# A change to a kernel

A Trainium2 kernel in Tile for eight cores. Each change is traced through the code before it is run; then its result is given, and at the end why.

## The inputs

From the reference program:

~~~python
D_MODEL = 1024
BATCH = 1
SEQ = 1024
DEPTH = 1
GRID_W = 64
CTX_LEN = 256
HEAD_DIM = 64
N_Q_HEADS = 8
N_KV_HEADS = 2
Q_PER_KV = N_Q_HEADS // N_KV_HEADS
ATTN_WIDTH = N_Q_HEADS * HEAD_DIM
KV_WIDTH = N_KV_HEADS * HEAD_DIM
WINDOW = 128
BLOCK = 128
ROPE_BASE = 10000.0
ROPE_PAIRS = HEAD_DIM // 4
CONV_WIDTH = D_MODEL // 2
CONV_K = 3
PEER_HEADS = 8
PEER_KEY_DIM = 256
PEER_N_KEYS = 128
PEER_N_EXPERTS = PEER_N_KEYS * PEER_N_KEYS
PEER_TOPK = 16
PEER_CHUNK = 128
N_MOD = 6
EPS = 1e-6
NEG_INF = -1e30
PROJ_SIZES = (ATTN_WIDTH, KV_WIDTH, KV_WIDTH, CONV_WIDTH, CONV_WIDTH, CONV_WIDTH, D_MODEL, D_MODEL)
PROJ_WIDTH = sum(PROJ_SIZES)
PROJ_SPLITS = tuple(int(s) for s in np.cumsum(PROJ_SIZES)[:-1])
KV_START = ATTN_WIDTH
KV_END = ATTN_WIDTH + 2 * KV_WIDTH
kernel_name = "hybrid_swa_shortconv_peer_dit_layer"
_drawn_inputs = setup_float32
def setup_float32(seed: int = 0) -> dict:
    key = jax.random.key(0)
    ks = jax.random.split(key, 19)
    def nrm(k, shape, s):
        return jax.random.normal(k, shape, jnp.float32) * s
    return {
        "x": nrm(ks[0], (BATCH, SEQ, D_MODEL), 1.0),
        "c": nrm(ks[1], (BATCH, D_MODEL), 1.0),
        "ctx": nrm(ks[2], (BATCH, CTX_LEN, D_MODEL), 1.0),
        "c_ctx": nrm(ks[3], (D_MODEL,), 1.0),
        "w_mod": nrm(ks[4], (DEPTH, D_MODEL, N_MOD * D_MODEL), D_MODEL ** -0.5),
        "b_mod": nrm(ks[5], (DEPTH, N_MOD * D_MODEL), 0.02),
        "norm1_g": 1.0 + nrm(ks[6], (DEPTH, D_MODEL), 0.02),
        "norm2_g": 1.0 + nrm(ks[7], (DEPTH, D_MODEL), 0.02),
        "w_in": nrm(ks[8], (DEPTH, D_MODEL, PROJ_WIDTH), D_MODEL ** -0.5),
        "attn_sink": nrm(ks[9], (DEPTH, N_Q_HEADS), 1.0),
        "conv_w": nrm(ks[10], (DEPTH, CONV_K, CONV_WIDTH), CONV_K ** -0.5),
        "w_attn_out": nrm(ks[11], (DEPTH, ATTN_WIDTH, D_MODEL), ATTN_WIDTH ** -0.5),
        "w_conv_out": nrm(ks[12], (DEPTH, CONV_WIDTH, D_MODEL), CONV_WIDTH ** -0.5),
        "w_mix_out": nrm(ks[13], (DEPTH, D_MODEL, D_MODEL), D_MODEL ** -0.5),
        "peer_w_q": nrm(ks[14], (DEPTH, D_MODEL, PEER_HEADS * PEER_KEY_DIM), D_MODEL ** -0.5),
        "peer_sub_keys": nrm(ks[15], (DEPTH, PEER_HEADS, 2, PEER_N_KEYS, PEER_KEY_DIM // 2),
                             (PEER_KEY_DIM // 2) ** -0.5),
        "peer_u": nrm(ks[16], (DEPTH, PEER_N_EXPERTS, D_MODEL), D_MODEL ** -0.5),
        "peer_v": nrm(ks[17], (DEPTH, PEER_N_EXPERTS, D_MODEL), 0.5),
        "final_g": 1.0 + nrm(ks[18], (D_MODEL,), 0.02),
    }
def setup_float32(seed=0):
    import zlib
    import numpy as np
    out = dict(_drawn_inputs(seed))
    spreads = {}
    factors = {'attn_sink': 8.0, 'final_g': 2.917}
    for name, (base, spread) in spreads.items():
        noise = np.random.default_rng([zlib.crc32(name.encode()), seed]).standard_normal(out[name].shape)
        drawn = base * np.exp(spread * noise) if base else spread * noise
        out[name] = jnp.asarray(drawn.astype(out[name].dtype))
    for name, factor in factors.items():
        out[name] = (out[name] * factor).astype(out[name].dtype)
    return out
def setup_inputs():
    return {k: jnp.asarray(v).astype(jnp.bfloat16) for k, v in setup_float32(0).items()}
~~~

## The kernel

This version passes the check below. Parts that the changes do not touch are left out, as marked.

~~~python
import numpy as np
import ml_dtypes
import concourse.bass as bass
from concourse import mybir
F32 = mybir.dt.float32
BF = mybir.dt.bfloat16
I32 = mybir.dt.int32
U32 = mybir.dt.uint32
ALU = mybir.AluOpType
ACT = mybir.ActivationFunctionType
AX = mybir.AxisListType
RG = [list(range(8))]
NEG = -1.0e30
def input_shard_spec():
    A = ("core_a", "core_b", "hbm")
    return {
        "w_mod": (None, None, A),
        "peer_v": (None, A, None),
    }
def _tables():
    pos = np.arange(-128, 1152)
    row = np.floor_divide(pos, 64).astype(np.float32)
# ... lines 23 to 26 left out
    for p in range(128):
        d = p % 64
        base = row if d < 32 else col
        dd = d % 32
        ang = base * inv[dd % 16]
        cos[p] = np.cos(ang)
        sin[p] = np.sin(ang) * (-1.0 if dd < 16 else 1.0)
    tab = np.zeros((8, 128, 384 * 3 + 256 + 2), np.float32)
    a = np.arange(128)
# ... lines 36 to 58 left out
def kernel(tc, ins, outs):
    nc = tc.nc
    pid = nc.sync.partition_id()
    V, S, G, T = nc.vector, nc.scalar, nc.gpsimd, nc.tensor
# ... lines 63 to 65 left out
    idf_d = nc.inline_tensor(np.concatenate([np.eye(128), np.ones((128, 128))], 1).astype(np.float32), name="idf_d")
    last = {}
    def coll(dst, src, **kw):
        with tc.collective(replica_groups=RG, shared_outs=[dst], sems=1) as cc:
            (r,) = cc.sems
            inc = cc.remote_dma_broadcast_einops(dst, src, remote_sem=r, **kw)
            last["wait"] = cc.wait_inc(r, inc, acquire=[dst])
    x_d, w_in = ins["x"][0], ins["w_in"][0]
    with tc.sbuf_pool(name="P0", bufs=1) as P0:
        cst = P0.tile([128, 644], BF, name="cst")
        idf = P0.tile([128, 256], F32, name="idf")
        ident, perm, ones = cst[:, 0:128], cst[:, 128:256], cst[:, 256:384]
        vT = P0.tile([128, 92], F32, name="vT")
        modC = P0.tile([128, 48], F32, name="modC")
        a2 = P0.tile([128, 8], F32, name="a2")
        x2T = P0.tile([128, 8, 128], F32, name="x2T")
        h2o = P0.tile([128, 8, 128], BF, name="h2o")
        nhalf = P0.tile([128, 8], F32, name="nhalf")
        iox = P0.tile([128, 128, 16], BF, name="iox")
        ioi = P0.tile([128, 512], I32, name="ioi")
# ... lines 86 to 88 left out
        wqkv_xb = P0.tile([128, 16384], BF, tag="T1", name="wqkv_xb")
# ... lines 90 to 92 left out
        wc_wqp = P0.tile([128, 16384], BF, tag="wqv", name="wc_wqp")
        wc = [wc_wqp[:, 4096 * i:4096 * i + 4096].rearrange("p (k c) -> p k c", k=8) for i in range(3)]
        wqp = wc_wqp[:, 12288:16384].rearrange("p (k r g d) -> p k r g d", k=8, r=4, g=2)
        t14 = [P0.tile([128, 512], F32, tag=f"ur{i}", name=f"t{i}") for i in range(4)]
        ld = nc.sync.dma_start
        sl_ = nc.scalar.dma_start
        with tc.sbuf_pool(name="S1", bufs=1) as S1, tc.psum_pool(name="PS1", bufs=2) as PS1:
            def bk(name, tag, shape=(128, 512), dt=F32):
                return PS1.tile(list(shape), dt, tag=tag, bufs=1 if tag in ("tr", "op") else 2, name=name)
            hT = S1.tile([128, 8, 640], BF, name="hT")
            wao = S1.tile([128, 4, 1024], BF, name="wao")
            wco = S1.tile([128, 4, 1024], BF, name="wco")
            wga = S1.tile([128, 8, 1024], BF, name="wga")
            wgv = S1.tile([128, 8, 1024], BF, name="wgv")
            wm = S1.tile([128, 8, 768], BF, tag="mix", name="wm")
            xn = S1.tile([128, 5, 1024], BF, tag="xn", name="xn")
            tab = S1.tile([128, 1410], BF, name="tab")
            vecs = S1.tile([128, 128], BF, name="vecs")
            sinkb = S1.tile([128, 8], BF, name="sinkb")
            cvec = S1.tile([16, 128], BF, name="cvec")
            ld(out=cvec[0:8, :], in_=ins["c"][0].rearrange("(a b) -> a b", b=128))
            sl_(out=cvec[8:16, :], in_=ins["c_ctx"][:].rearrange("(a b) -> a b", b=128))
            ld(out=xb[:, 1, :], in_=x_d[bass.ds(pid * 128, 128), :])
            sl_(out=cst[:], in_=cst_d[:, :])
            ld(out=xb[:, 0, :], in_=x_d[bass.ds(((pid + 7) % 8) * 128, 128), :])
            ld(out=xb[:, 2, :], in_=x_d[bass.ds(((pid + 1) % 8) * 128, 128), :])
            wmv = ins["w_mod"][0].rearrange("(k p) c -> p k c", p=128)
            for q in range(4):
                ld(out=wm[:, 2 * q:2 * q + 2, :], in_=wmv[:, 2 * q:2 * q + 2, :])
            ld(out=xb[:, 3:5, :], in_=ins["ctx"][0].rearrange("(b p) d -> p b d", p=128))
            sl_(out=vecs[0:48, :], in_=ins["b_mod"][0].rearrange("(a b) -> a b", b=128))
            sl_(out=vecs[48:56, :], in_=ins["norm1_g"][0].rearrange("(a b) -> a b", b=128))
            sl_(out=vecs[56:64, :], in_=ins["norm2_g"][0].rearrange("(a b) -> a b", b=128))
            sl_(out=vecs[76:84, :], in_=ins["final_g"][:].rearrange("(a b) -> a b", b=128))
            sl_(out=vecs[64:76, :], in_=ins["conv_w"][0].rearrange("j (a b) -> (j a) b", b=128))
            wv = w_in.rearrange("(k p) c -> p k c", p=128)
            for q in range(2):
                ld(out=wqkv[:, 2 * q:2 * q + 2, :], in_=wv[:, 2 * q:2 * q + 2, 0:768])
            ss = S1.tile([128, 5], F32, name="ss")
            var = S1.tile([128, 5], F32, name="var")
            rst = S1.tile([128, 5], F32, name="rst")
            junk = S1.tile([128, 1024], BF, tag="junk", name="junk")
            junk2 = S1.tile([128, 1024], BF, tag="junk2", name="junk2")
            def square(b, on_act):
                if on_act:
                    S.activation(junk[:], xb[:, b, :], ACT.Square, accum_out=ss[:, b:b + 1])
                else:
                    V.tensor_tensor_reduce(out=junk2[:], in0=xb[:, b, :], in1=xb[:, b, :], scale=1.0, scalar=0.0,
                                           op0=ALU.mult, op1=ALU.add, accum_out=ss[:, b:b + 1])
            def rstd(b0, b1):
                V.tensor_scalar(var[:, b0:b1], ss[:, b0:b1], 1.0 / 1024, 1e-6, op0=ALU.mult, op1=ALU.add)
                G.tensor_tensor(rst[:, b0:b1], var[:, b0:b1], nhalf[:, b0:b1], op=ALU.pow)
            tpc = bk("tpc", "p", (128, 16), BF)
            T.transpose(tpc[:], cvec[:], ident[0:16, 0:16])
            cT_ = S1.tile([128, 16], F32, name="cT_")
            V.tensor_copy(cT_[:], tpc[:])
            th = S1.tile([128, 16], F32, name="th")
            S.activation(th[:], cT_[:], ACT.Tanh, scale=0.5)
            sf = S1.tile([128, 16], F32, name="sf")
            V.scalar_tensor_tensor(sf[:], th[:], 1.0, cT_[:], op0=ALU.add, op1=ALU.mult)
            sil = S1.tile([128, 2, 8], BF, name="sil")
# ... lines 154 to 160 left out
            def tblock(b, tag):
                tp = bk(f"tp{b}", tag, (128, 8, 128), BF)
                for k in range(8):
                    T.transpose(tp[:, k, :], xn[:, b, 128 * k:128 * k + 128], ident)
                return tp
            xTr = S1.tile([128, 8, 128], BF, name="xTr")
# ... lines 167 to 184 left out
            ms = S1.tile([128, 12], F32, name="ms")
            V.tensor_copy(ms[:], pm[:])
            mr = S1.tile([128, 8, 12], F32, name="mr")
# ... lines 188 to 191 left out
            ld(out=tab[:], in_=tab_d[bass.ds(pid, 1)].rearrange("a p f -> (a p) f"))
            ld(out=sinkb[:], in_=ins["attn_sink"][0][None, :].to_broadcast([128, 8]))
            for j, c0 in ((1, 1280), (2, 1792), (0, 768)):
                for q in range(2):
                    ld(out=wc[j][:, 4 * q:4 * q + 4, :], in_=wv[:, 4 * q:4 * q + 4, c0:c0 + 512])
            ld(out=idf[:], in_=idf_d[:, :])
            for q in range(4):
                for (w, c0) in ((wga, 2304), (wgv, 3328)):
                    ld(out=w[:, :, 256 * q:256 * q + 256], in_=wv[:, :, c0 + 256 * q:c0 + 256 * q + 256])
            ld(out=wco[:], in_=ins["w_conv_out"][0].rearrange("(k p) c -> p k c", p=128))
            ld(out=wao[:], in_=ins["w_attn_out"][0].rearrange("(k p) c -> p k c", p=128))
            wmix = S1.tile([128, 8, 1024], BF, tag="mix", name="wmix")
            mixv = ins["w_mix_out"][0].rearrange("(k p) c -> p k c", p=128)
            for q in range(4):
                ld(out=wmix[:, :, 256 * q:256 * q + 256], in_=mixv[:, :, 256 * q:256 * q + 256])
# ... lines 207 to 212 left out
            for g in range(2):
                for kh in range(2):
                    V.tensor_copy(wqp[:, 4 * kh:4 * kh + 4, :, g, :],
                                  wqkv[:, 4 * kh:4 * kh + 4, 256 * g:256 * g + 256].rearrange(
                                      "p k (r d) -> p k r d", r=4)) if kh == 0 else None
            mrv = mr[:].rearrange("p r (m two) -> p (r m) two", two=2)
            V.tensor_tensor(modC[:], mrv[:, :, 0], vT[:, 0:48], op=ALU.add)
            modX = S1.tile([128, 16], F32, name="modX")
            V.tensor_tensor(modX[:], mrv[:, 0:16, 1], vT[:, 0:16], op=ALU.add)
            a1 = S1.tile([128, 8], F32, name="a1")
            a1x = S1.tile([128, 8], F32, name="a1x")
            g1h = S1.tile([128, 8], F32, name="g1h")
            V.scalar_tensor_tensor(a1[:], modC[:, 8:16], 1.0, vT[:, 48:56], op0=ALU.add, op1=ALU.mult)
            V.scalar_tensor_tensor(a1x[:], modX[:, 8:16], 1.0, vT[:, 48:56], op0=ALU.add, op1=ALU.mult)
            for k in range(8):
                V.tensor_scalar(hT[:, k, 0:384], xnT[:, k, 0:384], a1[:, k:k + 1], modC[:, k:k + 1],
                                op0=ALU.mult, op1=ALU.add)
                S.activation(hT[:, k, 384:640], xnT[:, k, 384:640], ACT.Identity,
                             scale=a1x[:, k:k + 1], bias=modX[:, k:k + 1])
            for g in range(2):
                V.tensor_copy(wqp[:, 4:8, :, g, :],
# ... lines 234 to 247 left out
            KT = S1.tile([128, 640], BF, name="KT")
            qT = S1.tile([128, 512], BF, name="qT")
            kb = S1.tile([128, 384], BF, name="kb")
            qb = S1.tile([128, 512], BF, name="qb")
            S.copy(kb[:], kp)
            S.activation(qb[:], qp, ACT.Copy, scale=0.125)
            S.copy(KT[:, 384:640], kc)
            ksw = bk("ksw", "p", (128, 384))
# ... lines 256 to 270 left out
            Vg = S1.tile([128, 5, 128], BF, name="Vg")
# ... lines 272 to 277 left out
            z = S1.tile([128, 4, 130], F32, name="z")
            cv = S1.tile([128, 4, 128], F32, name="cv")
            cT = S1.tile([128, 4, 128], BF, name="cT")
            tgs, cvb = {}, {}
            def conv_in(c2, j):
                def run():
# ... lines 284 to 289 left out
                    if j == 1:
                        gcs = cvb["g"] = S1.tile([128, 2, 130], F32, tag="gcs", name=f"gcs{c2}")
                        S.copy(gcs[:], pt[:, :, 0:130])
                    else:
# ... lines 294 to 297 left out
                        for c in (2 * c2, 2 * c2 + 1):
                            CE = V
# ... lines 300 to 305 left out
            def conv_b(c2):
                def run():
                    pb = bk(f"pb{c2}", "p", (128, 2, 128))
                    for e in range(2):
                        c = 2 * c2 + e
                        for k in range(8):
                            T.matmul(pb[:, e, :], wc[0][:, k, 128 * c:128 * c + 128], hT[:, k, 128:256],
                                     start=(k == 0), stop=(k == 7))
                    V.tensor_tensor(cT[:, 2 * c2:2 * c2 + 2], pb[:], cv[:, 2 * c2:2 * c2 + 2], op=ALU.mult)
                return run
            def gate(q, nm):
                def run():
                    w = wga if nm == "a" else wgv
                    pgt = bk(f"pgt{nm}{q}", "p", (128, 2, 128))
                    for e in range(2):
                        c = 2 * q + e
                        for k in range(8):
                            T.matmul(pgt[:, e, :], w[:, k, 128 * c:128 * c + 128], hT[:, k, 128:256],
                                     start=(k == 0), stop=(k == 7))
                    if nm not in tgs:
                        tgs[nm] = S1.tile([128, 8, 128], BF, name=f"tg{nm}")
                    S.activation(tgs[nm][:, 2 * q:2 * q + 2, :], pgt[:], ACT.Tanh, scale=0.5)
                return run
            fill = [conv_in(0, 1), conv_in(0, 2), conv_in(1, 1), conv_in(1, 2), conv_b(0), conv_b(1)]
            fill += [gate(q, nm) for nm in ("a", "v") for q in range(4)]
            mx = S1.tile([128, 8], F32, name="mx")
            ngm = S1.tile([128, 8], F32, name="ngm")
            acc = S1.tile([128, 8], F32, name="acc")
            es = S1.tile([128, 8], F32, name="es")
            den = S1.tile([128, 8], F32, name="den")
            at = S1.tile([128, 8, 64], BF, name="at")
            sc_, Pt, PTt, opb = {}, {}, {}, {}
            PP = S1.tile([128, 6, 640], BF, tag="xn", name="PP")
            def scores(h):
                g, r = h // 4, h % 4
                sc = sc_[h] = bk(f"sc{h}", "s", (128, 1024))
                ql = qT[64 * g:64 * g + 64, 128 * r:128 * r + 128]
                T.matmul(sc[:, 0:384], ql, KT[64 * g:64 * g + 64, 0:384], start=True, stop=False)
                T.matmul(sc[:, 0:384], ident, tab[:, 768:1152], start=False, stop=True)
                T.matmul(sc[:, 384:512], ql, KT[64 * g:64 * g + 64, 384:512], start=True, stop=True)
                T.matmul(sc[:, 512:640], ql, KT[64 * g:64 * g + 64, 512:640], start=True, stop=True)
                V.tensor_reduce(mx[:, h:h + 1], sc[:, 0:640], axis=AX.X, op=ALU.max)
                V.tensor_scalar(ngm[:, h:h + 1], mx[:, h:h + 1], sinkb[:, h:h + 1], -1.0, op0=ALU.max, op1=ALU.mult)
                P = Pt[h] = PP[:, h % 3, :]
                S.activation(P, sc[:, 0:640], ACT.Exp, bias=ngm[:, h:h + 1], accum_out=acc[:, h:h + 1])
            def probsT(h):
                tr = bk(f"tr{h}", "tr", (128, 5, 128), BF)
                for kt in range(5):
                    T.transpose(tr[:, kt, :], Pt[h][:, 128 * kt:128 * kt + 128], ident)
                PT = PTt[h] = PP[:, 3 + h % 3, :].rearrange("p (a b) -> p a b", a=5)
                if h % 2:
                    S.copy(PT, tr[:])
                else:
                    V.tensor_copy(PT, tr[:])
            def pv(h):
# ... lines 361 to 384 left out
            def branch(q, nm):
                w, src, tt = (wao, atT, tgs["a"]) if nm == "a" else (wco, cT, tgs["v"])
                py = bk(f"py{nm}{q}", "p", (128, 4, 128))
                for e in range(4):
                    c = 4 * q + e
                    for k in range(4):
                        T.matmul(py[:, e, :], w[:, k, 128 * c:128 * c + 128], src[:, k, :],
                                 start=(k == 0), stop=(k == 3))
                t5 = t14[(nm == "v") * 2 + q][:]
                V.scalar_tensor_tensor(t5, tt[:, 4 * q:4 * q + 4].rearrange("p a t -> p (a t)"), 1.0,
                                       py[:].rearrange("p a t -> p (a t)"), op0=ALU.add, op1=ALU.mult)
                tms[nm, q] = t5
            mg = S1.tile([128, 8, 128], BF, name="mg")
            def merge(q):
                V.tensor_tensor(mg[:, 4 * q:4 * q + 4, :].rearrange("p a t -> p (a t)"), tms["a", q], tms["v", q],
                                op=ALU.add)
# ... lines 401 to 406 left out
            atT = S1.tile([128, 4, 128], BF, name="atT")
# ... lines 408 to 418 left out
            UT = P0.tile([128, 16, 8, 128], BF, tag="T1", name="UT")
            wq = P0.tile([128, 8, 2048], BF, tag="wqv", name="wq")
            ur = [P0.tile([128, 1024], BF, tag=f"ur{i}", name=f"ur{i}") for i in range(4)]
            wqv = ins["peer_w_q"][0].rearrange("(k p) c -> p k c", p=128)
            uv = ins["peer_u"][0].rearrange("(c i p) d -> c i p d", c=8, p=128)
            def load_u(i):
                u = ur[i] if i < 4 else P0.tile([128, 1024], BF, tag=f"ur{i % 4}", name=f"ur{i}")
                ld(out=u[:], in_=uv[bass.ds(pid, 1), i].rearrange("a p d -> (a p) d"))
                return u
            def load_wq(q):
                ld(out=wq[:, :, 256 * q:256 * q + 256], in_=wqv[:, :, 256 * q:256 * q + 256])
# ... lines 430 to 432 left out
            sq = S1.tile([128, 8, 128], BF, tag="junk", name="sq")
            for q in range(2):
                px = bk(f"px{q}", "p", (128, 4, 128))
                for e in range(4):
# ... lines 437 to 440 left out
                    V.scalar_tensor_tensor(x2T[:, c, :], px[:, e, :], g1h[:, c:c + 1], xTr[:, c, :],
                                           op0=ALU.mult, op1=ALU.add)
                S.activation(sq[:, 4 * q:4 * q + 4, :], x2T[:, 4 * q:4 * q + 4, :], ACT.Square)
            ps_ = bk("pss", "tr", (128, 1))
            for c in range(8):
                T.matmul(ps_[:], sq[:, c, :], ones[:, 0:1], start=(c == 0), stop=(c == 7))
            var2 = S1.tile([128, 1], F32, name="var2")
            rs2 = S1.tile([128, 1], F32, name="rs2")
            V.tensor_scalar(var2[:], ps_[:], 1.0 / 1024, 1e-6, op0=ALU.mult, op1=ALU.add)
            G.tensor_tensor(rs2[:], var2[:], nhalf[:, 0:1], op=ALU.pow)
            dg = S1.tile([128, 128], F32, name="dg")
# ... lines 452 to 454 left out
            h2n = S1.tile([128, 8, 128], BF, tag="junk2", name="h2n")
# ... lines 456 to 458 left out
            for c in range(8):
                if c in (0, 1, 2):
                    S.activation(h2o[:, c, :], h2n[:, c, :], ACT.Identity, scale=a2[:, c:c + 1],
                                 bias=modC[:, 24 + c:25 + c])
                else:
                    V.tensor_scalar(h2o[:, c, :], h2n[:, c, :], a2[:, c:c + 1], modC[:, 24 + c:25 + c],
                                    op0=ALU.mult, op1=ALU.add)
            for q in range(5, 8):
                V.tensor_copy(wq[0:1, 0, 256 * q:256 * q + 1], h2o[0:1, 7, 0:1])
        with tc.sbuf_pool(name="S2", bufs=1, reuse_waits="tile") as S2, \
                tc.psum_pool(name="PS", bufs=8, reuse_waits="tile") as PS, \
                tc.manual_schedule(engines={mybir.EngineType.PE}):
            def bank(name, shape=(128, 512), dt=F32):
                return PS.tile(list(shape), dt, tag="p", name=name)
            h2a = S2.tile([128, 8, 8, 128], BF, tag="h2a", name="h2a")
            keys = S2.tile([128, 16, 128], BF, tag="kl0", name="keys")
            keysT = S2.tile([128, 16, 128], BF, tag="kl1", name="keysT")
            qhT = S2.tile([128, 16, 128], BF, name="qhT")
            SC = S2.tile([128, 16, 128], F32, tag="sc", name="SC")
            AWh = S2.tile([128, 2, 8, 16, 32], BF, name="AWh")
            AW2 = S2.tile([128, 8, 16, 32], BF, name="AW2")
            Gr = [S2.tile([128, 8, 512], BF, name=f"Gr{i}") for i in range(2)]
            Gs = [S2.tile([128, 128, 32], BF, tag=f"Gs{i}", name=f"Gs{i}") for i in range(2)]
            coll(h2a[:].rearrange("p r k t -> p r (k t)"), h2o[:].rearrange("p k t -> p (k t)"),
                 repeat="R p f -> S p R f")
            for q in range(5, 8):
                load_wq(q)
            ld(out=keys[:], in_=ins["peer_sub_keys"][0].rearrange("h p n d -> n (h p) d"))
            def trans_u(i, u):
                tu = bank(f"tu{i}", (128, 8, 128), BF)
                for k in range(8):
                    T.transpose(tu[:, k, :], u[:, 128 * k:128 * k + 128], ident)
                S.copy(UT[:, i], tu[:])
            def query(q):
                pq = bank(f"pq{q}", (128, 4, 128))
                for e in range(4):
                    c = 4 * q + e
                    for k in range(8):
                        T.matmul(pq[:, e, :], wq[:, k, 128 * c:128 * c + 128], h2o[:, k, :],
                                 start=(k == 0), stop=(k == 7))
                S.copy(qhT[:, 4 * q:4 * q + 4, :], pq[:])
            def score(q):
                psc = bank(f"psc{q}", (128, 512))
                for e in range(4):
                    c = 4 * q + e
                    T.matmul(psc[:, 128 * e:128 * e + 128], qhT[:, c, :], keysT[:, c, :], start=True, stop=True)
                V.scalar_tensor_tensor(SC[:, 4 * q:4 * q + 4, :].rearrange("p a b -> p (a b)").bitcast(I32),
                                       psc[:].bitcast(I32), -128, ioi[:], op0=ALU.bitwise_and, op1=ALU.bitwise_or)
            def keysT_all():
                for q2 in range(4):
                    tk = bank(f"tk{q2}", (128, 4, 128), BF)
                    for e in range(4):
                        T.transpose(tk[:, e, :], keys[:, 4 * q2 + e, :], ident)
                    S.copy(keysT[:, 4 * q2:4 * q2 + 4, :], tk[:])
            query(0)
            query(1)
            for i in range(4):
                trans_u(i, us[i])
            def topk_all(kx):
                v16 = S2.tile([128, 16, 16], F32, name="v16")
                cand = S2.tile([128, 8, 50], F32, name="cand")
                idb = S2.tile([128, 8, 50], I32, name="idb")
                i1 = S2.tile([128, 8, 16], I32, name="i1")
                j2 = S2.tile([128, 8, 16], I32, name="j2")
                best = S2.tile([128, 8, 16], F32, name="best")
                for c in range(16):
                    V.max(out=v16[:, c, 0:8], in_=SC[:, c, :])
                    V.match_replace(out=SC[:, c, :], in_to_replace=v16[:, c, 0:8], in_values=SC[:, c, :],
                                    imm_value=-3e38)
                    V.max(out=v16[:, c, 8:16], in_=SC[:, c, :])
                v16v = v16[:].rearrange("p (h two) a -> p h two a", two=2)
                v1, v2 = v16v[:, :, 0, :], v16v[:, :, 1, :]
                v16i = v16[:].bitcast(I32).rearrange("p (h two) a -> p h two a", two=2)
                V.tensor_scalar(i1[:], v16i[:, :, 0, :], 127, 7, op0=ALU.bitwise_and, op1=ALU.logical_shift_left)
                V.tensor_scalar(j2[:], v16i[:, :, 1, :], 127, None, op0=ALU.bitwise_and)
                off = 0
                for (a0, na, nb) in ((0, 1, 16), (1, 1, 8), (2, 1, 5), (3, 1, 4), (4, 1, 3), (5, 3, 2), (8, 8, 1)):
                    n = na * nb
                    def pair(dst, s1, s2, op):
                        if na == 1:
                            V.tensor_tensor(dst[:, :, off:off + n], s1[:, :, a0:a0 + 1].to_broadcast([128, 8, nb]),
                                            s2[:, :, 0:nb], op=op)
                        elif nb == 1:
                            V.tensor_tensor(dst[:, :, off:off + n], s1[:, :, a0:a0 + na],
                                            s2[:, :, 0:1].to_broadcast([128, 8, na]), op=op)
                        else:
                            V.tensor_tensor(dst[:, :, off:off + n].rearrange("p h (a b) -> p h a b", a=na),
                                            s1[:, :, a0:a0 + na, None].to_broadcast([128, 8, na, nb]),
                                            s2[:, :, None, 0:nb].to_broadcast([128, 8, na, nb]), op=op)
                    pair(cand, v1, v2, ALU.add)
                    pair(idb, i1, j2, ALU.bitwise_or)
                    off += n
                cI = cand[:].rearrange("p h a -> p (h a)").bitcast(I32)
                V.tensor_scalar_add_int(cI, cI, 0x2000)
                V.scalar_tensor_tensor(cI, cI, -16384, idb[:].rearrange("p h a -> p (h a)"),
                                       op0=ALU.bitwise_and, op1=ALU.bitwise_or)
                for h in range(8):
                    V.max(out=best[:, h, 0:8], in_=cand[:, h, :])
                    V.match_replace(out=cand[:, h, :], in_to_replace=best[:, h, 0:8], in_values=cand[:, h, :],
                                    imm_value=-3e38)
                    V.max(out=best[:, h, 8:16], in_=cand[:, h, :])
                bI = best[:].bitcast(I32).rearrange("p h a -> p (h a)")
                bx = S2.tile([128, 4, 128], I32, name="bx")
                V.tensor_scalar(bx[:, 0, :], bI, 0x3800, 11, op0=ALU.bitwise_and, op1=ALU.logical_shift_right)
                V.tensor_scalar(bx[:, 1, :], bI, 0x780, 7, op0=ALU.bitwise_and, op1=ALU.logical_shift_right)
                V.tensor_scalar(bx[:, 2, :], bI, 127, None, op0=ALU.bitwise_and)
                V.tensor_scalar(bx[:, 3, :], bI, -16384, None, op0=ALU.bitwise_and)
                V.tensor_copy(kx[:, 0:3, :], bx[:, 0:3, :])
                bv = bx[:, 3, :].bitcast(F32).rearrange("p (h a) -> p h a", h=8)
                V.tensor_scalar(eidx[:], bI, 0x3FFF, None, op0=ALU.bitwise_and)
                ex = S2.tile([128, 8, 16], F32, name="ex")
                V.tensor_tensor(ex[:], bv, bv[:, :, 0:1].to_broadcast([128, 8, 16]), op=ALU.subtract)
                S.activation(ex[:], ex[:], ACT.Exp)
                sm = S2.tile([128, 8], F32, name="sm")
                V.tensor_reduce(sm[:], ex[:], axis=AX.X, op=ALU.add)
                V.reciprocal(sm[:], sm[:])
                V.tensor_tensor(kx[:, 3, :].rearrange("p (h a) -> p h a", h=8), ex[:],
                                sm[:, :, None].to_broadcast([128, 8, 16]), op=ALU.mult)
            kx = S2.tile([128, 4, 128], BF, name="kx")
            eidx = S2.tile([128, 128], I32, name="eidx")
            IX = S2.tile([128, 32], U32, name="IX")
            aP = S2.tile([128, 32], F32, name="aP")
            aQ = S2.tile([128, 128], F32, name="aQ")
            hr = S2.tile([128, 8, 4, 32], BF, tag="hr", name="hr")
            hrep = S2.tile([128, 1024], BF, name="hrep")
            gj = S2.tile([128, 1024], BF, name="gj")
            gk = [S2.tile([128, 1024], BF, name=f"gk{i}") for i in range(2)]
            kT = S2.tile([128, 4, 128], BF, name="kT")
            RR = S2.tile([128, 2, 128, 16], BF, tag="sc", name="RR")
            R = [RR[:, i] for i in range(2)]
            L = [S2.tile([128, 8, 16, 16], BF, tag=f"kl{i}", name=f"L{i}") for i in range(2)]
            A8 = S2.tile([128, 8, 16], BF, name="A8")
            B16 = S2.tile([128, 16, 16], BF, name="B16")
            def keys_T():
                pk = bank("pk", (128, 4, 128), BF)
                for e in range(4):
                    T.transpose(pk[:, e, :], kx[:, e, :], ident)
                V.tensor_copy(kT[:], pk[:])
            def onehot(qt, u2):
                b = u2
                t0 = 32 * qt + 16 * u2
                def kc_(e, n):
                    return kT[:, e, None, t0:t0 + 16].to_broadcast([128, n, 16])
                V.tensor_tensor(A8[:], iox[:, 0:8, :], kc_(0, 8), op=ALU.is_equal)
                V.tensor_tensor(A8[:], A8[:], kc_(3, 8), op=ALU.mult)
                V.tensor_tensor(B16[:], iox[:, 0:16, :], kc_(1, 16), op=ALU.is_equal)
                V.tensor_tensor(L[b][:], A8[:, :, None, :].to_broadcast([128, 8, 16, 16]),
                                B16[:, None, :, :].to_broadcast([128, 8, 16, 16]), op=ALU.mult)
                V.tensor_tensor(R[b], iox[:], kc_(2, 128), op=ALU.is_equal)
            def gmat(qt, u2):
                b = u2
                Lv = L[b][:].rearrange("p a b t -> p (a b) t")
                for f in range(4):
                    pG = bank(f"pG{qt}{u2}{f}", (128, 4, 128))
                    for e in range(4):
                        t = 4 * f + e
                        T.matmul(pG[:, e, :], R[b][:, :, t], Lv[:, :, t], start=True, stop=True)
                    c0 = 16 * u2 + 4 * f
                    S.copy(Gs[qt % 2][:, :, c0:c0 + 4], pG[:].rearrange("p t i -> p i t"))
                if u2 == 1:
                    coll(Gr[qt % 2][:], Gs[qt % 2][:].rearrange("p (s i) t -> p s (i t)", s=8),
                         rearrange="R P S F -> S P R F")
            def gate_w(qt):
                dst = AWh[:, qt] if qt < 2 else AW2[:]
                dst = dst.rearrange("p r i t -> p (r i t)")
                src = Gr[qt % 2][:].rearrange("p r f -> p (r f)")
                for e in range(2):
                    V.tensor_tensor(dst[:, 2048 * e:2048 * e + 2048], dst[:, 2048 * e:2048 * e + 2048],
                                    src[:, 2048 * e:2048 * e + 2048], op=ALU.mult)
            def act(g, i):
                if g == 0:
                    pa = bank(f"pa0_{i}", (128, 2, 8, 32))
                    rhs = [h2a[:, :, k, 0:64].rearrange("p r (q t) -> p q r t", q=2) for k in range(8)]
                    dst = AWh[:, :, :, i, :].rearrange("p q r t -> p (q r) t")
                    src = pa[:].rearrange("p q r t -> p (q r) t")
                else:
                    pa = bank(f"pa2_{i}", (128, 8, 32))
                    rhs = [h2a[:, :, k, 64:96] for k in range(8)]
                    dst, src = AW2[:, :, i, :], pa[:]
                for k in range(8):
                    T.matmul(pa[:], UT[:, i, k, :], rhs[k], start=(k == 0), stop=(k == 7))
                S.activation(dst, src, ACT.Gelu)
            def gather_setup():
                for s4 in range(4):
                    V.tensor_copy(IX[32 * s4:32 * s4 + 32, :].bitcast(I32), eidx[96:128, 32 * s4:32 * s4 + 32])
            def h2_rows():
                V.tensor_copy(hr[:], h2o[:, :, None, 96:128].to_broadcast([128, 8, 4, 32]))
                ph = bank("ph", (128, 8, 128), BF)
                for k in range(8):
                    T.transpose(ph[:, k, :], hr[:, k].rearrange("p a t -> p (a t)"), ident)
                V.tensor_copy(hrep[:], ph[:].rearrange("p k d -> p (k d)"))
            def gather(j):
                gi = G.indirect_dma_start(GB[:, j % 16, :], None, ins["peer_u"][0],
                                          bass.IndirectOffsetOnAxis(IX[:, j:j + 1], 0))
                tc.add_manual_dep(gi.ins, last["g2"].ins.name,
                                  mybir.DependencyInfo(mybir.DependencyClass.NoSync, mybir.DependencyReason.DATA),
                                  reason="gathers behind the weight exchange")
                if j % 2 == 0:
                    V.tensor_tensor_reduce(out=gj[:], in0=GB[:, j % 16, :], in1=hrep[:], scale=1.0, scalar=0.0,
                                           op0=ALU.mult, op1=ALU.add, accum_out=aP[:, j:j + 1])
                else:
                    t = gk[(j // 2) % 2]
                    V.tensor_tensor(t[:], GB[:, j % 16, :], hrep[:], op=ALU.mult)
                    S.activation(t[:], t[:], ACT.Copy, accum_out=aP[:, j:j + 1])
            def gather_end():
                S.activation(aP[:], aP[:], ACT.Gelu)
                for s4 in range(4):
                    V.tensor_copy(aQ[96:128, 32 * s4:32 * s4 + 32], aP[32 * s4:32 * s4 + 32, :])
                V.tensor_tensor(kx[96:128, 3, :], kx[96:128, 3, :], aQ[96:128, :], op=ALU.mult)
            def gather_T():
                pk3 = bank("pk3", (128, 32), BF)
                T.transpose(pk3[:], kx[96:128, 3, :], ident[96:128, 96:128])
                V.tensor_copy(kT[:, 3, 96:128], pk3[:])
            h2_rows()
            us += [load_u(i) for i in range(4, 8)]
            def tu_next(i):
                if i < 16:
                    trans_u(i, us[i])
                    if i + 4 < 16:
                        us.append(load_u(i + 4))
            for i in range(3):
                act(0, i)
            query(2)
            keysT_all()
            score(0)
            score(1)
            query(3)
            tu_next(4)
            score(2)
            score(3)
            topk_all(kx)
            gather_setup()
            todo = []
            for i in range(3, 16):
                act(0, i)
                tu_next(i + 2)
                if i == 12:
                    keys_T()
                    onehot(0, 0)
                    onehot(0, 1)
            vt = P0.tile([128, 16, 1024], BF, tag="wqv", name="vt")
            vv = ins["peer_v"][0].rearrange("(i p) d -> p i d", p=128)
            for q in range(8):
                ld(out=vt[:, 2 * q:2 * q + 2, :], in_=vv[:, 2 * q:2 * q + 2, :])
            marks = {0: 0, 2: 1, 5: 2, 8: 3, 11: 4, 13: 5}
            for i in range(16):
                act(2, i)
                if i in marks:
                    n = marks[i]
                    gmat(n // 2, n % 2)
                    if n == 3:
                        gate_w(0)
                    if n == 5:
                        gate_w(1)
                    elif n + 2 < 6:
                        onehot((n + 2) // 2, (n + 2) % 2)
            last["g2"] = last["wait"]
            gate_w(2)
            GB = P0.tile([128, 16, 1024], BF, tag="T1", name="GB")
            Os = [P0.tile([128, 1024], BF, tag=f"ur{i}", name=f"Os{i}") for i in range(4)]
            OrT = S2.tile([128, 4, 1024], BF, tag="Gs0", name="OrT")
            Or = [OrT[:, i] for i in range(4)]
            outv = outs[0][0].rearrange("(r t) d -> t r d", r=8)
            later = []
            n_pair = 0
            def run_due(n):
                while later and later[0][0] <= n:
                    later.pop(0)[1]()
            def finish_group(o, nt, parts):
                p3 = bank(f"p3{o}", (nt, 1))
                for c in range(8):
                    T.matmul(p3[:], parts["sq"][:, c, :], ones[:, 0:1], start=(c == 0), stop=(c == 7))
                r3 = S2.tile([64, 2], F32, tag="r3", name=f"r3{o}")
                V.tensor_scalar(r3[0:nt, 0:1], p3[:], 1.0 / 1024, 1e-6, op0=ALU.mult, op1=ALU.add)
                G.tensor_tensor(r3[0:nt, 1:2], r3[0:nt, 0:1], nhalf[0:nt, 0:1], op=ALU.pow)
                ob = S2.tile([64, 1024], BF, tag="ob", name=f"ob{o}")
                S.activation(ob[0:nt, 0:512], parts["tf0"][:], ACT.Copy, scale=r3[0:nt, 1:2])
                V.tensor_scalar(ob[0:nt, 512:1024], parts["tf1"][:], r3[0:nt, 1:2], None, op0=ALU.mult)
                orr = S2.tile([64, 8, 1024], BF, tag="h2a", name=f"orr{o}")
                coll(orr[0:nt], ob[0:nt, :], repeat="R p f -> S p R f")
                ld(out=outv[o:o + nt], in_=orr[0:nt])
            def summed(o, nt, dp, parts):
                pr = bank(f"pr{o}_{dp}", (128, 2, nt))
                orv = Or[dp][:, 0:16 * nt].rearrange("p (r e t) -> p r e t", r=8, e=2)
                for r in range(8):
                    T.matmul(pr[:], ident, orv[:, r], start=(r == 0), stop=(r == 7))
                xv = x2T[:, 2 * dp:2 * dp + 2, o:o + nt]
                V.tensor_tensor(xv, xv, pr[:], op=ALU.add)
                S.activation(parts["sq"][:, 2 * dp:2 * dp + 2, :], xv, ACT.Square)
                for e in range(2):
                    c = 2 * dp + e
                    V.tensor_scalar(x2T[:, c, o:o + nt], x2T[:, c, o:o + nt], vT[:, 76 + c:77 + c], None, op0=ALU.mult)
            def turned(o, nt, dp, parts):
                if dp % 2 == 0:
                    parts[f"tf{dp // 2}"] = bank(f"tf{o}{dp}", (nt, 512))
                tf = parts[f"tf{dp // 2}"]
                for e in range(2):
                    c = 2 * dp + e
                    T.transpose(tf[:, 128 * (c % 4):128 * (c % 4) + 128], x2T[:, c, o:o + nt], idf[:, 0:128])
            for (o, nt) in ((0, 64), (64, 32), (96, 32)):
                parts = {"sq": S2.tile([128, 8, nt], BF, tag="sq3", name=f"sq3{o}")}
                if o == 64:
                    gather_end()
                if o == 96:
                    grv = Gr[1][:].rearrange("p r (i t) -> p r i t", i=16)
                for dp in range(4):
                    osv = Os[dp][:, 0:16 * nt].rearrange("p (r e t) -> p r e t", r=8, e=2)
                    pob = None
                    for e in range(2):
                        dc = 2 * dp + e
                        if o == 0:
                            po = bank(f"po{o}_{dc}", (128, 16, 32))
                            rhs = [AWh[:, :, :, i, :].rearrange("p q r t -> p (q r) t") for i in range(16)]
                            po_ = po[:]
                        else:
                            if e == 0:
                                pob = bank(f"po{o}_{dc}", (128, 2, 8, 32))
                            po_ = pob[:, e]
                            rhs = [(AW2[:, :, i, :] if o == 64 else grv[:, :, i, :]) for i in range(16)]
                        for i in range(16):
                            T.matmul(po_, vt[:, i, 128 * dc:128 * dc + 128], rhs[i], start=(i == 0), stop=(i == 15))
                        if o == 0:
                            dst = osv[:, :, e, :].rearrange("p r (q t) -> p q r t", q=2)
                            src = po[:].rearrange("p (q r) t -> p q r t", q=2)
                        else:
                            dst, src = osv[:, :, e, :], po_
                        if e == 0:
                            S.activation(dst, src, ACT.Copy, scale=modC[:, 40 + dc:41 + dc])
                        else:
                            V.tensor_scalar(dst, src, modC[:, 40 + dc:41 + dc], None, op0=ALU.mult)
                        if o == 0:
                            for j in range(5 * dc, min(32, 5 * dc + 5)):
                                gather(j)
                    coll(Or[dp][:, 0:16 * nt].rearrange("p (r f) -> p r f", r=8),
                         Os[dp][:, 0:16 * nt].rearrange("p (r f) -> p r f", r=8), rearrange="R P S F -> S P R F")
                    run_due(n_pair)
                    later.append((n_pair + 2, lambda o=o, nt=nt, dp=dp, parts=parts: summed(o, nt, dp, parts)))
                    later.append((n_pair + 3, lambda o=o, nt=nt, dp=dp, parts=parts: turned(o, nt, dp, parts)))
                    later.sort(key=lambda e: e[0])
                    n_pair += 1
                    if o == 64:
                        if dp == 0:
                            gather_T()
                            onehot(3, 0)
                            onehot(3, 1)
                        if dp == 1:
                            gmat(3, 0)
                        if dp == 2:
                            gmat(3, 1)
                later.append((n_pair + 2.5, lambda o=o, nt=nt, parts=parts: finish_group(o, nt, parts)))
            run_due(10 ** 6)
~~~

## The check

Each version is built for the chip and then run in the instruction-level simulator with its race detector on. The run must end, and the outputs must be finite and agree with the reference within bounds. A version can fail by a data race, a semaphore race, a deadlock, NaN or inf, wrong values, a read of memory that it has not written, or a refusal by the build. The simulator fills memory that was never written with NaN and refuses most reads of bytes that still belong to an earlier tile. Tile gives a tile its slot at its first write; tiles of one tag take their slots in the order in which the code first writes them, while other ready work may be reordered; a deadlock over slots is found when the kernel is built.

## Change 1, to the kernel above

~~~diff
--- before.py
+++ after.py
@@ -648,17 +648,20 @@
                     T.transpose(ph[:, k, :], hr[:, k].rearrange("p a t -> p (a t)"), ident)
                 V.tensor_copy(hrep[:], ph[:].rearrange("p k d -> p (k d)"))
             def gather(j):
-                gi = G.indirect_dma_start(GB[:, j % 16, :], None, ins["peer_u"][0],
+                gb = P0.tile([128, 1024], BF, tag=f"ur{j}", name=f"ge{j}")[:] if j < 4 else GB[:, j % 16, :]
+                gi = G.indirect_dma_start(gb, None, ins["peer_u"][0],
                                           bass.IndirectOffsetOnAxis(IX[:, j:j + 1], 0))
-                tc.add_manual_dep(gi.ins, last["g2"].ins.name,
-                                  mybir.DependencyInfo(mybir.DependencyClass.NoSync, mybir.DependencyReason.DATA),
-                                  reason="gathers behind the weight exchange")
-                if j % 2 == 0:
-                    V.tensor_tensor_reduce(out=gj[:], in0=GB[:, j % 16, :], in1=hrep[:], scale=1.0, scalar=0.0,
+                if j >= 4:
+                    tc.add_manual_dep(gi.ins, last["g2"].ins.name,
+                                      mybir.DependencyInfo(mybir.DependencyClass.NoSync,
+                                                           mybir.DependencyReason.DATA),
+                                      reason="gathers behind the weight exchange")
+                if j % 4 == 0:
+                    V.tensor_tensor_reduce(out=gj[:], in0=gb, in1=hrep[:], scale=1.0, scalar=0.0,
                                            op0=ALU.mult, op1=ALU.add, accum_out=aP[:, j:j + 1])
                 else:
-                    t = gk[(j // 2) % 2]
-                    V.tensor_tensor(t[:], GB[:, j % 16, :], hrep[:], op=ALU.mult)
+                    t = gk[j % 2]
+                    V.tensor_tensor(t[:], gb, hrep[:], op=ALU.mult)
                     S.activation(t[:], t[:], ACT.Copy, accum_out=aP[:, j:j + 1])
             def gather_end():
                 S.activation(aP[:], aP[:], ACT.Gelu)
@@ -705,6 +708,8 @@
                 act(2, i)
                 if i in marks:
                     n = marks[i]
+                    if n >= 2:
+                        gather(n - 2)
                     gmat(n // 2, n % 2)
                     if n == 3:
                         gate_w(0)
@@ -759,6 +764,9 @@
                 parts = {"sq": S2.tile([128, 8, nt], BF, tag="sq3", name=f"sq3{o}")}
                 if o == 64:
                     gather_end()
+                    gather_T()
+                    onehot(3, 0)
+                    onehot(3, 1)
                 if o == 96:
                     grv = Gr[1][:].rearrange("p r (i t) -> p r i t", i=16)
                 for dp in range(4):
@@ -782,28 +790,24 @@
                             src = po[:].rearrange("p (q r) t -> p q r t", q=2)
                         else:
                             dst, src = osv[:, :, e, :], po_
-                        if e == 0:
+                        if e == 0 or o == 0:
                             S.activation(dst, src, ACT.Copy, scale=modC[:, 40 + dc:41 + dc])
                         else:
                             V.tensor_scalar(dst, src, modC[:, 40 + dc:41 + dc], None, op0=ALU.mult)
                         if o == 0:
-                            for j in range(5 * dc, min(32, 5 * dc + 5)):
+                            for j in range(4 + 4 * dc, min(32, 8 + 4 * dc)):
                                 gather(j)
                     coll(Or[dp][:, 0:16 * nt].rearrange("p (r f) -> p r f", r=8),
                          Os[dp][:, 0:16 * nt].rearrange("p (r f) -> p r f", r=8), rearrange="R P S F -> S P R F")
                     run_due(n_pair)
-                    later.append((n_pair + 2, lambda o=o, nt=nt, dp=dp, parts=parts: summed(o, nt, dp, parts)))
-                    later.append((n_pair + 3, lambda o=o, nt=nt, dp=dp, parts=parts: turned(o, nt, dp, parts)))
+                    later.append((n_pair + 1 + (o == 0), lambda o=o, nt=nt, dp=dp, parts=parts: summed(o, nt, dp, parts)))
+                    later.append((n_pair + 2 + 2 * (o == 0), lambda o=o, nt=nt, dp=dp, parts=parts: turned(o, nt, dp, parts)))
                     later.sort(key=lambda e: e[0])
                     n_pair += 1
                     if o == 64:
                         if dp == 0:
-                            gather_T()
-                            onehot(3, 0)
-                            onehot(3, 1)
+                            gmat(3, 0)
                         if dp == 1:
-                            gmat(3, 0)
-                        if dp == 2:
                             gmat(3, 1)
-                later.append((n_pair + 2.5, lambda o=o, nt=nt, parts=parts: finish_group(o, nt, parts)))
+                later.append((n_pair + 1.5 + 2 * (o == 0), lambda o=o, nt=nt, parts=parts: finish_group(o, nt, parts)))
             run_due(10 ** 6)
~~~

### Trace

1. The diff, hunk by hunk.
 - `gather`: for `j < 4` the destination becomes a P0 tile `ge{j}` (tag `ur{j}`, [128,1024] BF) instead of `GB[:, j % 16, :]`, and the manual dependency on `last["g2"]` goes. The fused reduce now runs for `j % 4 == 0`, otherwise `gk[j % 2]`.
 - `act(2, i)` loop: `gather(n - 2)` at marks with `n >= 2`.
 - Start of group `o == 64`: `gather_T()` and both `onehot(3, ·)` move ahead of the dp loop.
 - dp loop: for `o == 0` both evacuations go to ScalarE; gathers run over `range(4 + 4*dc, min(32, 8 + 4*dc))`.
 - `later` keys: summed at +2 (o=0) or +1; turned at +4 or +2.
 - `gmat(3, ·)` moves to dp 0 and 1; the finish key becomes +3.5 or +1.5. The tiles with tags `sq3`, `r3`, `ob` and the tf banks follow these keys.

2. Is every gather column made exactly once? Marks with n = 2, 3, 4, 5 at i = 5, 8, 11, 13 give j = 0, 1, 2, 3. In the o=0 group dc=0 gives 4..7, dc=3 gives 16..19, dc=6 gives 28..31, and dc=7 gives `range(32, 32)`, empty. All 32 columns of `aP` are written before `gather_end`.

3. Do the early gathers use names that do not exist yet? `GB` and `last["g2"]` are bound after the act(2) loop, but the conditional expression reaches `GB` only for `j >= 4`, and `if j >= 4:` guards `last["g2"]`. `IX` was filled by `gather_setup()` (four blocks of 32 partitions, 32 columns) and `hrep` by `h2_rows()`, both earlier. `P0` is still open.

4. Does tag `ur{j}` clash? Its users in order are t14[j] (512 F32 = 2048 bytes), ur0..ur3, the reloads up to ur12..ur15, now `ge{j}` (1024 BF = 2048 bytes), then `Os[j]`. The last load, `load_u(15)`, comes from `tu_next(11)`; `trans_u(15)` runs in the i=13 trip of the g=0 loop, before any act(2). So `ge{j}` waits for transposes already ahead on the PE, and `Os[j]` waits only for the VectorE product of column j. Write order equals chain order, and no slot grows.

5. Dropping the manual edge: does data ordering depend on it? It was a NoSync edge to the exchange wait. The early gathers touch only `peer_u`, `IX` and `ge{j}`, and each of those is an ordinary tracked tile or an input. Nothing in the exchange shares these bytes.

6. `gk[j % 2]`: j=1 uses gk1, j=2 gk0, j=3 gk1, j=5 gk1. Reuse by consecutive odd columns is a write after a ScalarE access to the same tile, which Tile tracks. Columns with j%4 == 2 take the BF product path that odd columns already used, still summed into fp32 `aP`; the change in rounding is of the same size as before.

7. Operands of the moved evacuation: `S.activation(dst, src, ACT.Copy, scale=modC[...])` reads PSUM and writes SBUF, both open to ScalarE, and the e=0 half has the same shape. GB slots: j=4..15 write 4..15, j=16..19 write 0..3 for the first time, and 20..31 reuse 4..15 after their VectorE reads.

8. Can `gather_T()` at the head of o=64 block the PE for ever? PE is under `tc.manual_schedule`, so its stream follows the written order. The transpose needs `kx`, which needs the gathers; those need UT free for GB (act(2,15), already ahead) and g2 (exchanges from gmat(2,·), ahead). No later PE instruction is involved, so this closes.

9. Now the deferred work, by hand. o=0, pairs n=0..3: summed at 2, 3, 4, 5; turned at 4, 5, 6, 7; finish is appended with n_pair=4, key 7.5. o=64, pairs n=4..7: summed at 5, 6, 7, 8; turned at 6, 7, 8, 9; finish 9.5. The unsorted finish append is harmless because each is the largest key present.
 Emission: `run_due(5)`: turned(0,1), summed(0,3), summed(64,0). `run_due(6)`: turned(0,2), turned(64,0), summed(64,1). `run_due(7)`: turned(0,3), turned(64,1), summed(64,2). `run_due(8)`, first call of o=96: finish(0), and the rest.

10. Which storage spans these? `parts["sq"]` is tag `sq3` in `S2`, opened with `bufs=1`, with no override on the tile. So sq30, sq364 and sq396 take one slot in turn. sq30 is released only after its last reader, the matmuls `T.matmul(p3[:], parts["sq"][:, c, :], ...)` in finish(0), emitted in `run_due(8)`. sq364 is first written in summed(64,0): `S.activation(parts["sq"][:, 2 * dp:2 * dp + 2, :], xv, ACT.Square)`, emitted in `run_due(5)`. That Square cannot start until finish(0)'s p3 matmuls have run.

11. Does the PE need that Square before it reaches finish(0)? turned(64,0) transposes `x2T[:, c, 64:96]` for c = 0, 1. Those values come from summed(64,0)'s `V.tensor_scalar(x2T[:, c, o:o + nt], ...)`, which overwrites in place exactly the `xv` that the Square reads. So the multiply must wait for the Square (write after read), and the transpose for the multiply (read after write). turned(64,0) stands in `run_due(6)`, ahead of finish(0) in `run_due(8)` on the PE.

12. The cycle: p3 matmuls of finish(0) → behind turned(64,0) in PE order → multiply of summed(64,0) → Square of summed(64,0) → slot `sq3` → p3 matmuls of finish(0). ScalarE and VectorE reordering does not help, since every link is data, a slot or the fixed PE order.

13. Could the old keys have held the same cycle? There finish(0) had 4+2.5 = 6.5, summed(64,0) 6 and turned(64,0) 7. The PE reached the p3 matmuls before turned(64,0), and summed(64,0)'s own matmuls use `Or` and `ident`, not `sq`. The slot was freed, then the Square ran. The new keys put turned(64,0) at 6 against finish(0) at 7.5, and that inversion is the difference.

14. Remaining places, briefly. tf banks: up to two for o=0 and two for o=64 live together, within 8. `Or[dp]`: summed(0,dp) is due at dp+2, before the o=64 exchange of the same dp at n = 4+dp. `Gr[1]`: gmat(3,·) precedes `grv` at o=96, and gate_w(1) read it earlier.

15. Weighing: early gathers, tags, names, operand rules and exchange buffers close. The single fault is the slot cycle on `sq3`, which holds on every schedule that keeps PE order and would be met when slots are allotted at build time. The forecast is a deadlock; the remaining doubt is whether manual scheduling truly fixes PE order.

Verdict before the run: it deadlocks (chance of passing: 4 in 100).

### Result

The version deadlocked.

~~~text
concourse.bass_interp.DeadlockException: Deadlock detected!
Tile sq364_2545 (needed by I-2708, InstActivation from kernel.py::752) is waiting for a slot of tag 'sq3' of pool 'S2' (bufs=1); all of that tag's slots are held by sq30_2225.
If the tiles on a line above must be live at the same time, raise bufs= for their tag or give some of them another tag.
Core 0, ins I-2709, InstTensorScalarPtr from kernel.py::755 deadlocked waiting for instruction I-2708, InstActivation from kernel.py::752 to complete in instruction I-2709
Core 0, ins I-2710, InstTensorScalarPtr from kernel.py::755 deadlocked waiting for instruction I-2708, InstActivation from kernel.py::752 to complete in instruction I-2710
Core 0, ins I-2782, InstMatmult from kernel.py::762 deadlocked waiting for instruction I-2709, InstTensorScalarPtr from kernel.py::755 to complete in instruction I-2782
Core 0, ins I-2783, InstMatmult from kernel.py::762 deadlocked waiting for instruction I-2710, InstTensorScalarPtr from kernel.py::755 to complete in instruction I-2783
Core 0, ins I-2783, InstMatmult from kernel.py::762 deadlocked waiting for instruction I-2782, InstMatmult from kernel.py::762 to start in instruction I-2783
Core 0, ins I-2785, InstMatmult from kernel.py::749 deadlocked waiting for instruction I-2783, InstMatmult from kernel.py::762 to start in instruction I-2785
Core 0, ins I-2785, InstMatmult from kernel.py::749 deadlocked waiting for instruction I-2782, InstMatmult from kernel.py::762 to start in instruction I-2785
Core 0, ins I-2786, InstMatmult from kernel.py::749 deadlocked waiting for instruction I-2785, InstMatmult from kernel.py::749 to start in instruction I-2786
Core 0, ins I-2787, InstMatmult from kernel.py::749 deadlocked waiting for ins
~~~

## Trying a fix

Steps 10 to 12 of the trace found this: `sq364_2545` waits for `sq30_2225` in I-2708; I-2709 and I-2710 wait for I-2708, and transposes I-2782 and I-2783 wait for them. `sq364` needs other storage; tag `hr`, dead after `h2_rows()`, supplies it without growing `S2`.

~~~diff
--- before.py
+++ after.py
@@ -762,5 +762,5 @@
                     T.transpose(tf[:, 128 * (c % 4):128 * (c % 4) + 128], x2T[:, c, o:o + nt], idf[:, 0:128])
             for (o, nt) in ((0, 64), (64, 32), (96, 32)):
-                parts = {"sq": S2.tile([128, 8, nt], BF, tag="sq3", name=f"sq3{o}")}
+                parts = {"sq": S2.tile([128, 8, nt], BF, tag="hr" if o == 64 else "sq3", name=f"sq3{o}")}
                 if o == 64:
                     gather_end()
~~~

`sq364` needs 512 bytes per partition and `hr` has 2048, free after the early `ph` transposes, so its Square no longer waits for finish(0). `sq396` is first written at key 9, after finish(0) at 7.5 on the PE, so that reuse closes. PSUM holds at most three tf banks together. The remaining doubt is a fault beyond the cut message, or the rounding of the columns moved to the BF product. Chance of passing: 89 in 100.

The patched version passed the check.

The patched version passed, so the cycle is gone for the check; it was not run on a chip. The patch cures the fault and keeps every line of change 1; `sq396` still waits for finish(0). "at most three tf banks together" is false: turned(64,2) follows finish(0) in `run_due(8)` and can be written before the two o=0 banks are evacuated, so four, within eight. By the same reading `bufs=2` on `sq3` would break the cycle too, for 1,024 bytes more per partition; it was not run, and the printed code does not show whether that room is free.

## Why change 1 failed

The deciding rule, that a first write waits while another tile holds the only slot of its tag, is shown by the message; that the p3 matmuls are the holder's last readers is read from the code. Before change 1 the tag was the same and the keys protected it: finish(0) at 4+2.5 = 6.5 stood ahead of turned(64,0) at 7.

On a chip. The build stops while the instructions are being ordered, so no program exists and nothing reaches a chip.

The trace in hindsight. The forecast was right. Step 9 decided it by running the `later` keys by hand, with steps 10 to 12 closing the slot, the write-after-read on `x2T` and the PE order; step 13 correctly found why the old keys escaped. The doubt left in step 15, whether manual scheduling fixes PE order, is settled here: the message shows PE instructions waiting for earlier ones to start. The early gathers, the `ur` and `gk` reuse and the tf banks were closed by steps 2 to 7 and 14, and the patched version keeps those lines and passes.

To carry over. When a change alters the keys of deferred work, list the new emission order on the manually scheduled engine. For each tag whose slots successive groups reuse, find the old tile that has to free a slot for the new one, and check that no instruction waiting on the new tile's first write stands on that engine ahead of a last use of the old tile, or ahead of an instruction which such a use needs.
